# A change to a kernel

A Trainium2 kernel in raw Bass. Each change is traced through the code before it is run; then its result is given, and at the end why.

## The inputs

From the reference program:

~~~python
D_MODEL = 2048
BATCH = 1
SEQ = 256
DEPTH = 1
N_BRANCH = 4
BRANCH_WIDTH = D_MODEL // 4
LRU_WIDTH = BRANCH_WIDTH
LRU_BLOCKS = 8
LRU_BLOCK_DIM = LRU_WIDTH // LRU_BLOCKS
LRU_CONV = 4
LRU_C = 8.0
POOL_WIDTH = BRANCH_WIDTH
POOL_WINDOWS = (2, 4, 8, 16)
POOL_GROUPS = 4
POOL_GROUP_DIM = POOL_WIDTH // POOL_GROUPS
SCONV_WIDTH = BRANCH_WIDTH
SCONV_K = 3
ATTN_HEADS = 8
HEAD_DIM = BRANCH_WIDTH // ATTN_HEADS
ATTN_WIDTH = ATTN_HEADS * HEAD_DIM
Q_BLOCK = 128
D_FF = 4 * D_MODEL
EPS = 1e-6
IN_SIZES = (LRU_WIDTH, POOL_WIDTH, 3 * SCONV_WIDTH, 3 * ATTN_WIDTH, ATTN_HEADS, N_BRANCH * D_MODEL)
N_IN = sum(IN_SIZES)
MIX_WIDTH = D_MODEL // 2
N_BRANCHES = 3
CHUNK = 128
GM_WIDTH = MIX_WIDTH
GM_GROUP_CH = 128
GM_GROUPS = GM_WIDTH // GM_GROUP_CH
S5_WIDTH = MIX_WIDTH
S5_GROUP_CH = 16
S5_GROUPS = S5_WIDTH // S5_GROUP_CH
S5_STATE = 64
DT_MIN = 1e-3
DT_MAX = 1e-1
SB_WIDTH = MIX_WIDTH
SB_HEAD_DIM = 128
SB_HEADS = SB_WIDTH // SB_HEAD_DIM
SB_BLOCK = 128
def setup_inputs(seed=0):
    out = dict(first_inputs(seed))
    for name, value in second_inputs(seed + 1).items():
        if name != "x":
            out[name + "_2"] = value
    return out
def setup_inputs(seed=0):
    import zlib
    import numpy as np
    out = dict(_drawn_inputs(seed))
    spreads = {}
    factors = {'lru_br': 32.478,
     'lru_bi': 22.932,
     'q_norm_g': 4.41,
     'k_norm_g': 4.533,
     'norm1_g_2': 2.731,
     'b_gate_2': 4.159,
     'gm_norm_g_2': 8.0,
     'gm_b_s_2': 3.024,
     's5_lambda_re_2': 64.0,
     's5_lambda_im_2': 64.0,
     's5_log_dt_2': 64.0,
     's5_b_re_2': 64.0,
     's5_b_im_2': 64.0,
     's5_c_re_2': 64.0,
     's5_c_im_2': 64.0,
     's5_b_glu_2': 64.0,
     'norm2_g_2': 5.715}
    for name, (base, spread) in spreads.items():
        noise = np.random.default_rng([zlib.crc32(name.encode()), seed]).standard_normal(out[name].shape)
        drawn = base * np.exp(spread * noise) if base else spread * noise
        out[name] = __import__('jax').numpy.asarray(drawn.astype(out[name].dtype))
    for name, factor in factors.items():
        out[name] = (out[name] * factor).astype(out[name].dtype)
    return out
~~~

## The kernel

This version passes the check below. Parts that the changes do not touch are left out, as marked.

~~~python
import concourse.bass as bass
from concourse import mybir
from contextlib import ExitStack
F32 = mybir.dt.float32
F32R = mybir.dt.float32r
ACT = mybir.ActivationFunctionType
ALU = mybir.AluOpType
AX = mybir.AxisListType.X
P = 128
T = 256
NT = T // P
D = 2048
# ... lines 13 to 20 left out
SL = 1024
# ... lines 22 to 29 left out
def build(nc, A, out):
    with ExitStack() as ctx:
        def sb(name, shape, dt=F32):
            return ctx.enter_context(nc.sbuf_tensor(name, shape, dt))
        sems = {}
        def S(name):
            if name not in sems:
                sems[name] = ctx.enter_context(nc.semaphore(name))
            return sems[name]
        raw = sb("raw", [P, RING, UK * CH])
        whi = sb("whi", [P, RING, UK * CH], F32R)
        wlo = sb("wlo", [P, RING, UK * CH], F32R)
        XH = sb("XH", [P, KD, T], F32R)
        XL = sb("XL", [P, KD, T], F32R)
        NY = 24
        with nc.sbuf_tensor("Z", [P, 2 * NY * T], F32) as Z:
            pass
# ... lines 47 to 60 stand in the diff
        qg = sb("qg", [P, 2, 64])
        wf = sb("wf", [P, KD, 8])
        wfh = sb("wfh", [P, KD, 8], F32R)
        wfl = sb("wfl", [P, KD, 8], F32R)
        banks = ctx.enter_context(nc.psum_tensor("banks", [P, 8, CH], F32))
        PA = [[banks[:, 2 * b + t, :] for t in range(NT)] for b in range(2)]
        PU = [banks[:, 4 + t, :] for t in range(NT)]
        PT = [banks[:, 6 + t, :] for t in range(NT)]
# ... lines 69 to 90 left out
        def slot(t, i, n=1):
            return t[:, SL * i:SL * (i + n)]
# ... lines 93 to 96 left out
        X = tok(slot(W, 0, 4), D)
        XO = tok(slot(W, 10, 4), D)
        GB = slot(W, 8, 2)
        VG = slot(Z, 0)[0:64, 258:386]
        HB = [slot(W, 4 + i) for i in range(2)]
        B = 32
        M = tok(slot(W, 6, 4), D)
        TMP = [tok(slot(W, 10 + i)) for i in range(2)]
        ST = [tok(slot(W, i)) for i in range(2)]
        GT = [tok(slot(G, k)) for k in range(4)]
# ... lines 107 to 121 left out
        def prods1(n):
            return [Chunk(wb[k], CH * n, 2, "Y", 4 * k, "dve", ("prod", n, k)) for k in range(4)]
# ... lines 124 to 127 left out
        def prods2(n):
            return [Chunk(wb2[k], CH * n, 4, "Y", 8 * k, "dve", ("prod", n, k)) for k in (2, 0, 1)]
        glu = [Chunk(wglu, CH * h, 4, "Y", 8, "act", ("glu", h)) for h in range(2)]
# ... lines 131 to 166 left out
            return j * 16 + (u0[b, "m"] + 8)
        def chunk0(b):
            return NF * blocks.index(b)
        def yready(b, k):
            return S(f"y{b}{k}_ready")
# ... lines 172 to 178 stand in the diff
        P_X, P_P, P_Q = (ft(slot(W, i)) for i in (8, 9, 10))
# ... lines 180 to 186 stand in the diff
        QT2, KT2 = ft(slot(W, 9, 2)), ft(slot(W, 11, 2))
        A_E, A_W = slot(W, 13)[:, 0:384], slot(W, 13)[:, 384:768]
        VT, GV, GU = tok(slot(Z, 0, 2), 1024), tok(slot(Z, 6, 2), 1024), tok(slot(W, 0, 2), 1024)
        GMG = slot(W, 11)
        BT = [slot(Z, 2 + r).rearrange("p (i c) -> p i c", i=8) for r in range(2)]
        CT = [slot(Z, 8 + r).rearrange("p (i c) -> p i c", i=8) for r in range(2)]
        GW = slot(G, 3).rearrange("p (g c) -> p g c", g=8)
        BPAD = [slot(W, 4 + r) for r in range(2)]
        CPAD = [slot(W, 9 + r) for r in range(2)]
        BSRC = slot(Z, 10).rearrange("p (r j h) -> p r j h", r=2, j=32)
        CSRC = slot(Z, 4).rearrange("p (r i q) -> p r i q", r=2, i=8)
        GWSRC = slot(Z, 6).rearrange("p (g s) -> p g s", g=8)
        PLO = slot(Z, 11)[:, 0:256].rearrange("p (r k j) -> p r k j", r=2, k=4)
        PHI = slot(W, 13)[:, 768:1024].rearrange("p (r k j) -> p r k j", r=2, k=4)
        D_S, D_C, D_N = (slot(Z, 5)[:, 288 * i:288 * i + 288] for i in range(3))
# ... lines 202 to 214 stand in the diff
        S5Q, S5D, HQ2, HD2, GQ = 26, 5, 70, 5, 110
        S5_TILES = 32
        GLUQ = [8, 9, 11, 12]
        n_a = {b: u0[b, "b"] - u0[b, "a"] for b in blocks}
        BQ = [6 + 2 * n for n in range(10)]
        MT_SRC = [(m, i) for m in (CPAD[0], CPAD[1], BPAD[0], BPAD[1], slot(Z, 6)) for i in range(2)]
        MT_DST = [slot(m, j)[:, CH * i:CH * i + CH] for m, j in ((Z, 8), (Z, 9), (Z, 2), (Z, 3), (G, 3)) for i in range(2)]
        TURN1 = [("q", 17), ("k", 25), ("xa", 36), ("xp", 44), ("gc", 52), ("xc", 60), ("gb", 68)]
        TURN1_DST = {"q": slot(Z, 4), "k": slot(Z, 5), "xa": slot(W, 2), "xp": slot(W, 8), "gc": slot(W, 11),
                     "xc": slot(W, 12), "gb": slot(W, 2)}
        MB = [slot(Z, 6), slot(Z, 0)]
# ... lines 226 to 228 left out
        TBANK = {2: PT[0]}
        sbase = {2: 0}
        YN = {(1, 0): 1, (1, 1): 1, (1, 2): 1, (1, 3): 4, (2, 0): 4, (2, 1): 4, (2, 2): 8}
        def bias_buf(n, k):
            if n == 0:
                return slot(W, 9, 2)[:, CH * k:CH * k + CH]
            return slot(W, 12)[:, CH * ((3 * n + k) % 2):CH * ((3 * n + k) % 2) + CH]
# ... lines 236 to 265 left out
        def x_pair(q, i):
            if q in turned_pairs:
                return HB[1][:, 2 * T * (i % 2):2 * T * (i % 2) + 2 * T]
            return PT[q % 2]
        def merged_pair(q, i):
            if q in turned_pairs:
                return M[:, i % 2, CH * (i // 2):CH * (i // 2) + CH]
            return PT[q % 2]
# ... lines 274 to 283 left out
        OUT_PARTS = [("dve", 1, 0, 0, SL), ("act", 1, 0, SL, D), ("dve", 2, 1, 0, 704), ("act", 2, 1, 1408, D), ("dve", 3, 1, 704, 1408)]
# ... lines 285 to 287 left out
        def _(sp_):
# ... lines 289 to 293 left out
            def tables():
                for j in range(S5_TILES):
                    yield S5Q + S5D * (j // 2) - (0 if j % 2 else 3) if j >= NTAB else 6 + j
                    if j == 0:
                        sp_.wait_ge(S("tables_saved"), 32 * S5_TILES // TG)
                    if j >= NTAB:
                        sp_.wait_ge(S("s5_state_ready"), j - NTAB + 1)
                    sp_.dma_start(TAB[j % NTAB], A["tables"][j]).then_inc(S(f"table_in{j % NTAB}"), 16)
# ... lines 302 to 335 left out
        def _(pool):
            count = [0]
            def chain(ins):
                count[0] += 1
# ... lines 340 to 351 stand in the diff
                    (SM, ALU.is_gt, NEG, 0, 1, -1), (S01, ALU.is_gt, 0.0, 0, 1, -1)):
                chain(nc.gpsimd.affine_select(out=m[:, :], in_=m[:, :], compare_op=op, fill=fill, base=base,
                                              pattern=[[step, m.shape[1]]], channel_multiplier=cm))
            nc.gpsimd.memset(NONE[:, :], -1.0).then_inc(S("masks_ready"), 1)
            va, vb = slot(Z, 0)[:, 0:P], slot(Z, 0)[:, P:2 * P]
            ld = slot(Z, 0)[:, 2 * P:2 * P + 2]
# ... lines 358 to 371 left out
            def block1():
# ... lines 373 to 376 left out
                chain(nc.gpsimd.memset(slot(G, 0), 0.0))
                for w, name in enumerate(("lru_wr", "lru_wi")):
                    for half in range(2):
                        pool.dma_start(bd[64 * half:64 * half + 64, w, :, 64 * half:64 * half + 64],
# ... lines 381 to 390 stand in the diff
                pool.wait_ge(S("vA_ready"), 1)
                pool.wait_ge(used, mlp_base(1, NF - 1))
                bsrc = BSRC
                for r, name in enumerate(("s5_b_re_2", "s5_b_im_2")):
# ... lines 395 to 403 left out
                nc.gpsimd.affine_select(out=gw, in_=gw, compare_op=ALU.is_ge, fill=0.0, base=0,
                                        pattern=[[0, 8], [-1, P]], channel_multiplier=1).then_inc(S("gm_w_tril"), 1)
                for j in range(S5_TILES):
                    tab, r, state = TAB[j % NTAB], ROT[j % 2], STATE[j % NS]
                    c, s = (tab[:, i].unsqueeze(1).to_broadcast([P, 2, T]) for i in range(2))
                    pool.wait_ge(S("s5_r_ready"), j + 1)
                    if j >= NS:
                        pool.wait_ge(S("s5_read"), j - NS + 1)
                    tt(state, r, c, ALU.mult)
                    chain(tt(STMP, r, s, ALU.mult))
                    tt(state[:, 0], state[:, 0], STMP[:, 1], ALU.subtract)
                    tt(state[:, 1], state[:, 1], STMP[:, 0], ALU.add).then_inc(S("s5_state_ready"), 1)
                    pool.wait_ge(S("s5_state_ready"), j + 1)
# ... lines 417 to 424 left out
            def make_tables():
                ta, tb = slot(W, 10), slot(W, 11)
                pool.wait_ge(S("s5_params_by_dve"), 4)
                for g in range(S5_TILES // TG):
# ... lines 429 to 433 left out
                    for k in range(8):
                        if k in (0, 6, 7):
                            pool.wait_ge(used, mlp_base(1, 1 + 3 * g + (0, 6, 7).index(k)) + 4)
                        n, pw = 1 << k, (PLO if k < 4 else PHI)[:, :, k % 4, TG * g:TG * g + TG]
                        a_ = ta[:, 0:TG * n].rearrange("p (j l) -> p j l", j=TG)
                        b_ = tb[:, 0:TG * n].rearrange("p (j l) -> p j l", j=TG)
                        pc, ps = (pw[:, i].unsqueeze(2).to_broadcast([P, TG, n]) for i in range(2))
                        c0, s0 = c[:, :, 0:n], s[:, :, 0:n]
                        tt(a_, c0, pc, ALU.mult)
                        chain(tt(b_, s0, ps, ALU.mult))
                        chain(tt(c[:, :, n:2 * n], a_, b_, ALU.subtract))
                        tt(a_, c0, ps, ALU.mult)
                        chain(tt(b_, s0, pc, ALU.mult))
                        chain(tt(s[:, :, n:2 * n], a_, b_, ALU.add))
                    for i, m in enumerate(TNEW):
                        pool.dma_start(A["tables"][TG * g:TG * g + TG, :, i, :].rearrange("j p t -> p j t"), m)\
                            .then_inc(S("tables_saved"), 16)
                pool.wait_ge(S("tables_saved"), 32 * S5_TILES // TG)
# ... lines 452 to 487 left out
        def _(act):
            st = {"hi": 0, "sq": 0, "norm": 0, "n": 0}
            def chain(ins):
                st["n"] += 1
                ins.then_inc(S("act_chain"), 1)
                act.wait_ge(S("act_chain"), st["n"])
            def a(out_, in_, f=ACT.Copy, **kw):
                return nc.scalar.activation(out_, in_, f, **kw)
# ... lines 496 to 500 left out
            def hi_upto(n):
                while st["hi"] < n:
                    hi(0, st["hi"])
                    st["hi"] += 1
            def squares(n, need, junk=12):
                act.wait_ge(*need)
                if st["sq"]:
                    act.wait_ge(S("squares"), st["sq"])
                for t in range(NT):
                    a(slot(W, junk)[:, CH * t:CH * t + CH], X[:, t, CH * n:CH * n + CH], ACT.Square,
                      accum_out=sq[:, NCH * t + n:NCH * t + n + 1]).then_inc(S("squares"), 1)
                st["sq"] += NT
            def root():
                rs = RS[st["norm"]]
                st["norm"] += 1
                act.wait_ge(S("mean_square"), st["norm"])
# ... lines 517 to 648 left out
                    a(TDST[b][tag][:, :, P * t:P * t + P], TBANK[b].rearrange("p (f t) -> p f t", t=P),
                      scale=scale).then_inc(S("stage_copied"), 1)
            def lru():
                yield 2
                act.wait_ge(S("wf_in"), 16)
# ... lines 654 to 667 stand in the diff
                    a(L_R[:, f, :], PU[1][:, 0:T], ACT.Exp, scale=-1.0, bias=nbr[:, f:f + 1])
                    a(L_G[:, f, :], PU[1][:, T:2 * T], ACT.Exp, scale=-1.0, bias=nbr[:, 4 + f:5 + f]).then_inc(S("lru_exp"), 1)
                yield LRUQ[3] + 4
                act.wait_ge(S("log_a"), 1)
                a(L_T, L_R, ACT.Tanh)
# ... lines 673 to 679 left out
            def pool_sconv():
                for h in range(2):
                    yield PMQ[h] + 2
                    act.wait_ge(S("pool_mm"), h + 1)
                    for g in range(2):
                        ins = a(P_P[:, 2 * h + g, :], PU[1][:, T * g:T * g + T], scale=pscale[:, 2 * h + g:2 * h + g + 1])
# ... lines 686 to 691 left out
            def attn1():
# ... lines 693 to 697 left out
                for h in range(8):
# ... lines 699 to 704 left out
                    a(p_[:, 0:P], PU[0][:, 0:P], ACT.Exp, bias=mx[:, 0:1], accum_out=rsm[:, 0:1])
                    a(p_[:, P:3 * P], PU[0][:, P:3 * P], ACT.Exp, bias=mx[:, 1:2], accum_out=rsm[:, 1:2]).then_inc(S("p_exp"), 1)
# ... lines 707 to 710 left out
                    a(PTB[h % 2], PT[0][:, 0:3 * P]).then_inc(S("pT_ready"), 1)
                    if h % 2:
# ... lines 713 to 715 left out
                        a(YH[:, 12 + i, :], PT[1][:, T * (i % 2):T * (i % 2) + T]).then_inc(S("y_hi13"), 1)
# ... lines 717 to 731 left out
            def s5a():
                for n in range(10):
                    yield BQ[n] + 2
                    act.wait_ge(S("s5_mT"), n + 1)
                    a(MT_DST[n], PT[1]).then_inc(S("s5_mT_copied"), 1)
                yield S5Q + 87
                act.wait_ge(S("s5_y"), 8)
                a(GS, GS, ACT.Gelu_apprx_tanh).then_inc(S("s5_g"), 1)
                for h in range(2):
                    yield S5Q + 88 + h
                    act.wait_ge(S("s5_g"), 1)
                    a(YH[:, 8 + 4 * h:12 + 4 * h, :], GS[:, 4 * h:4 * h + 4, :]).then_inc(S("s5_g_hi"), 1)
            def attn2():
                for h in range(8):
# ... lines 746 to 748 left out
                    if h:
                        act.wait_ge(S("tri_mm"), h)
                    chain(a(A_E, PT[0][:, 0:384], ACT.Abs))
                    chain(a(A_E, A_E, ACT.Exp, scale=-1.0))
                    a(A_E, A_E, ACT.Ln, bias=1.0).then_inc(S("ln_ready"), 1)
# ... lines 754 to 757 left out
                    act.wait_ge(S("tri_mm"), h + 1)
                    if h:
                        act.wait_ge(S("sb_mm"), h)
                    a(A_W, PT[0][:, 0:384], ACT.Exp).then_inc(S("sb_w"), 1)
                yield q0 + 9
                y_hi(7)
            def y_hi(h):
                act.wait_ge(S("sb_mm"), h + 1)
                a(YH[:, 16 + h, :], PT[1][:, T:2 * T]).then_inc(S("y_hi22"), 1)
            def gmlp():
# ... lines 768 to 777 left out
                for n in range(4):
# ... lines 779 to 782 left out
                    a(YH[:, 2 * n:2 * n + 2, :], PU[n % 2].rearrange("p (k t) -> p k t", t=T)).then_inc(S("y_hi20"), 1)
            def glu_out():
                for i in range(4):
                    yield n_a[2] + GLUQ[i] + 2
                    act.wait_ge(S("glu_T"), i + 1)
                    for kk in range(2):
                        f = 2 * i + kk
                        ins = a(SG[:, f, :], PT[i % 2][:, T * kk:T * kk + T], ACT.Sigmoid, bias=b_glu[:, f:f + 1])
# ... lines 791 to 804 left out
            def mlp(b):
                def moved(j, base, first, n, acc=4):
                    if first == 0:
# ... lines 808 to 810 left out
                    for m in range(first, first + n):
# ... lines 812 to 857 left out
            def last_tile(t):
                for i, (n, tile) in enumerate(LAST_TILES):
                    if tile == t:
                        act.wait_ge(S("last_added"), i + 1)
                        act.wait_ge(S("squares"), st["sq"])
# ... lines 863 to 877 left out
            a(LE, ident[:, 0:20]).then_inc(S("act_warm"), 1)
# ... lines 879 to 906 left out
        def _(dve):
            st = {"lo": 0, "norm": 0, "n": 0, "added": 0}
            tt, ts, stt = nc.vector.tensor_tensor, nc.vector.tensor_scalar, nc.vector.scalar_tensor_tensor
            def chain(ins):
                st["n"] += 1
                ins.then_inc(S("dve_chain"), 1)
                dve.wait_ge(S("dve_chain"), st["n"])
# ... lines 914 to 917 left out
            def lo_upto(n):
                while st["lo"] < n:
                    lo(0, st["lo"])
                    st["lo"] += 1
            def mean_square():
                m = st["norm"]
                st["norm"] += 1
# ... lines 925 to 927 left out
            def inverse_root():
                m = st["norm"] - 1
# ... lines 930 to 943 left out
            def x_lo(b, ph):
                (hi_, lo_), m = ((XH, XL) if ph == "a" else (YH, YL)), norms[b, ph]
                for i, p in enumerate(split_positions(b, ph)):
# ... lines 947 to 952 left out
                    for k in range(UK):
                        kt = UK * i + k
                        ins = stt(lo_[:, kt, :], src[:, T * k:T * k + T], gT[:, KD * m + kt:KD * m + kt + 1],
                                  hi_[:, kt, :].bitcast(F32), ALU.mult, ALU.subtract)
                    ins.then_inc(ts_split, 1)
            def evictions(b):
# ... lines 959 to 962 left out
                for ch in plan[b, "a"] + plan[b, "b"]:
# ... lines 964 to 966 left out
                    if ch.tag[0] == "gate":
# ... lines 968 to 970 left out
                        if n == 0 and k == 0:
                            yield end_of(b, ch) + 6
                            dve.wait_ge(S("s5_state_ready"), 32)
# ... lines 974 to 976 left out
                    elif ch.tag[0] == "prod":
# ... lines 978 to 986 left out
                        else:
                            st["added"] += 1
                            dst = TMP[st["added"] % 2]
                            if st["added"] > 2:
                                dve.wait_ge(S("tmp_added"), st["added"] - 2)
# ... lines 992 to 1002 left out
            def merge_lo(b):
                for i, p in enumerate(merge_positions(b)):
# ... lines 1005 to 1007 left out
                    tt(XL[:, c, :], merged_pair(q, i).rearrange("p (k t) -> p k t", t=T), XH[:, c, :].bitcast(F32),
                       ALU.subtract).then_inc(ts_split, 1)
# ... lines 1010 to 1021 left out
            def y_lo(b, k, kt, n, src, hi_count):
                dve.wait_ge(S(f"y_hi{b}{k}"), hi_count)
                tt(YL[:, kt:kt + n, :], src, YH[:, kt:kt + n, :].bitcast(F32), ALU.subtract).then_inc(yready(b, k), 1)
            def vectors():
                yield 6
                dve.wait_ge(S("vectors_in"), 16 * 13)
                vb3 = slot(Z, 0)[64:96, P:2 * P].rearrange("p (g e) -> p g e", g=2)
                nc.vector.tensor_copy(vb3, slot(Z, 0)[64:96, 2 * P:2 * P + 2].unsqueeze(2).to_broadcast([32, 2, 64]))\
# ... lines 1030 to 1032 left out
                chain(nc.vector.tensor_copy(vA, PT[0][:, 0:P]))
                nc.vector.tensor_copy(vB, PT[0][:, P:P + 96])
                ts(odd, even, -1.0, 1.0, ALU.mult, ALU.add).then_inc(S("vA_ready"), 1)
            def lru():
                yield 6
                dve.wait_ge(S("wf_hi"), 1)
                tt(wfl[:, :, :], wf[:, :, :], wfh[:, :, :].bitcast(F32), ALU.subtract).then_inc(S("wf_split"), 1)
# ... lines 1040 to 1044 left out
                for t in range(NT):
                    stt(LZ[:, 8 * t:8 * t + 8], PU[1][:, 8 * t:8 * t + 8], RS[0][:, t:t + 1], fb, ALU.mult, ALU.add)
# ... lines 1047 to 1054 left out
                chain(ts(LH, LQ, 2.0 / 17, None, ALU.mult))
                for c in (15, 13, 11, 9, 7, 5, 3):
                    if c in (15, 7):
                        yield 15 if c == 15 else 16
                    chain(stt(LH, LH, 2.0 / c, LQ, ALU.add, ALU.mult))
# ... lines 1060 to 1065 stand in the diff
                    x, u_ = L_X[:, f, :], L_U[:, f, :]
                    chain(ts(u_, x, conv_w[:, 12 + f:13 + f], conv_b[:, f:f + 1], ALU.mult, ALU.add))
                    for k in (2, 1, 0):
                        s = 3 - k
                        ins = stt(u_[:, s:T], x[:, 0:T - s], conv_w[:, 4 * k + f:4 * k + f + 1], u_[:, s:T], ALU.mult, ALU.add)
# ... lines 1071 to 1100 left out
            def pool():
                yield 49
                dve.wait_ge(S("sel_ready"), 1)
# ... lines 1104 to 1111 left out
                for g in range(4):
# ... lines 1113 to 1117 left out
                    tt(x[:, 0:win - 1], w_[:, 0:win - 1], x[:, 0:win - 1], ALU.subtract)
                    ins = stt(x[:, win - 1:T], w_[:, win - 1:T], 1.0 / win, x[:, win - 1:T], ALU.mult, ALU.subtract)
# ... lines 1120 to 1145 left out
            def attn1():
                for i, (m, f) in enumerate(((Q1, 1.0 / 8), (K1, 1.0))):
# ... lines 1148 to 1150 left out
                    flat = slot(W, 11 + i).rearrange("p (g e) -> p g e", e=64)
                    sq = slot(W, 3)
                    chain(tt(sq, slot(W, 11 + i), slot(W, 11 + i), ALU.mult))
# ... lines 1154 to 1161 left out
                    chain(tt(flat, flat, r16.unsqueeze(2).to_broadcast([P, 16, 64]), ALU.mult))
                    yield 16 + 8 * i
                    tt(flat, flat, qg[:, i, :].unsqueeze(1).to_broadcast([P, 16, 64]), ALU.mult).then_inc(S("qk_normed"), 1)
                for h in range(8):
# ... lines 1166 to 1170 left out
                    nc.vector.tensor_reduce(mx[:, 0:1], PU[0][:, 0:P], AX, ALU.max)
                    chain(nc.vector.tensor_reduce(mx[:, 1:2], PU[0][:, P:3 * P], AX, ALU.max))
# ... lines 1173 to 1179 left out
                    if h % 2:
                        yield q0 + 8
                        i = h // 2
                        y_lo(1, 3, 12 + i, 1, PT[1][:, T * (i % 2):T * (i % 2) + T].unsqueeze(1), i + 1)
            def s5_params():
# ... lines 1185 to 1196 left out
                chain(ts(D_N, D_N, magic, None, ALU.subtract))
# ... lines 1198 to 1230 left out
            def s5():
# ... lines 1232 to 1259 left out
                for j in range(32):
# ... lines 1261 to 1267 left out
                    dve.wait_ge(S(f"table_in{j % NTAB}"), 16 * (j // NTAB + 1))
# ... lines 1269 to 1272 left out
                    if j >= 2:
                        dve.wait_ge(S("s5_state_ready"), j - 1)
# ... lines 1275 to 1280 left out
            def skip(i):
                dve.wait_ge(S("s5_read"), 4 * i + 4)
                stt(GS[:, i, :], XI[:, i, :], s5_d[:, i:i + 1], PT[1][:, 0:T], ALU.mult, ALU.add).then_inc(S("s5_y"), 1)
            def attn2():
                for h in range(8):
# ... lines 1286 to 1290 left out
                    tt(A_E[:, 2 * P:3 * P], A_E[:, 2 * P:3 * P], S01[:, :], ALU.mult).then_inc(S("sp_ready"), 1)
# ... lines 1292 to 1319 left out
            def s5_g_lo():
                for h in range(2):
                    yield S5Q + 89 + h
                    dve.wait_ge(S("s5_g_hi"), h + 1)
                    tt(YL[:, 8 + 4 * h:12 + 4 * h, :], GS[:, 4 * h:4 * h + 4, :],
                       YH[:, 8 + 4 * h:12 + 4 * h, :].bitcast(F32), ALU.subtract).then_inc(S("s5_g_split"), 1)
# ... lines 1326 to 1333 left out
            def mlp(b):
# ... lines 1335 to 1383 left out
                if b != blocks[-1]:
                    dve.wait_ge(S("tables_saved"), 32 * S5_TILES // TG)
                hidden_lo(NF - 1, 1)
                st["lo"] = mlp_base(b, NF - 1)
# ... lines 1388 to 1451 left out
        def _(pe):
            st = {"norm": 0, "sb": 0, "s5_out": 0}
            def mm(out_, l, r, start=True, stop=True, **kw):
                return nc.tensor.matmul(out_, l, r, start=start, stop=stop, **kw)
            def tr(out_, in_):
                return nc.tensor.transpose(out_, in_, ident[:, :])
            def unit(base, i, lh, ll, kt, acc, first, last, tiles=range(NT)):
                pe.wait_ge(lo_done, base + (i + 1))
                for k in range(UK):
                    for t in tiles:
                        for n, (l, w) in enumerate(((lh, whi), (lh, wlo), (ll, whi))):
                            ins = mm(acc[t], l[:, kt + k, P * t:P * t + P], w[:, i % RING, CH * k:CH * k + CH],
                                     start=first and k == 0 and n == 0, stop=last and k == UK - 1 and n == 2)
# ... lines 1465 to 1471 left out
            def pair(r, src, c0):
                for k in range(UK):
                    for t in range(NT):
                        ins = tr(PT[r][:, T * k + P * t:T * k + P * t + P], src[:, t, c0 + P * k:c0 + P * k + P])
                ins.then_inc(ts_ready, 1)
            def gains():
                yield 2
                pe.wait_ge(S("gains_in"), 16 * 3)
                nc.tensor.transpose(PA[1][0][:, KD:5 * KD], VG, ident[0:64, 0:64]).then_inc(S("gains_T"), 1)
# ... lines 1481 to 1492 left out
            def vectors():
                yield 7
                pe.wait_ge(S("masks_ready"), 1)
                pe.wait_ge(S("dt_rows"), 1)
                pe.wait_ge(ts_split, ts0[1] + 8)
                tr(PT[0][:, 0:P], slot(Z, 0)[:, 0:P])
                nc.tensor.transpose(PT[0][:, P:P + 96], slot(Z, 0)[0:96, P:2 * P], ident[0:96, 0:96])\
# ... lines 1500 to 1512 left out
            def lru():
                yield 7
                pe.wait_ge(S("wf_split"), 1)
                for k in range(KD):
                    for n, (x, w) in enumerate(((XH, wfh), (XH, wfl), (XL, wfh))):
                        ins = mm(PU[1][0:8, 0:T], w[:, k, :], x[:, k, :], start=k == 0 and n == 0,
                                 stop=k == KD - 1 and n == 2)
                ins.then_inc(S("forget_mm"), 1)
# ... lines 1521 to 1527 stand in the diff
                pe.wait_ge(S("masks_ready"), 1)
                mm(PU[1][0:8, 0:T], LS[:, 0:8], UP[:, :])
                mm(PU[1][0:8, P:T], LS[:, 8:16], UP[:, 0:P], start=False, skip_group_check=True).then_inc(S("forget_mm"), 1)
                for f in range(4):
                    yield LRUQ[f]
                    pe.wait_ge(S("lru_u"), 1)
                    pe.wait_ge(S("small1_in"), 16 * 5)
# ... lines 1535 to 1541 stand in the diff
                for h in range(2):
                    yield PMQ[h]
                    pe.wait_ge(S("pool_done"), 1)
                    pe.wait_ge(S("lru_exp"), 4)
                    if h:
                        pe.wait_ge(S("pool_scaled"), 1)
# ... lines 1548 to 1569 stand in the diff
                    q0 = HQ1 + 5 * h
                    if h == 0:
                        yield q0
                        attn1_scores(0)
                    yield q0 + 4
# ... lines 1575 to 1577 left out
                    for i in range(3):
                        ins = tr(PT[0][:, P * i:P * i + P], PB[h % 2][:, P * i:P * i + P])
# ... lines 1580 to 1589 left out
                    y = PT[1][o:o + 64, T * (i % 2):T * (i % 2) + T]
                    mm(y, V1[:, 0, 64 * h:64 * h + 64], PTB[h % 2][:, 0:T])
                    mm(y[:, P:T], V1[:, 1, 64 * h:64 * h + 64], PTB[h % 2][:, T:3 * P], start=False,
                       skip_group_check=True)\
                        .then_inc(S("attn_mm"), 1)
            def s5():
                for n in range(10):
# ... lines 1597 to 1605 left out
                    for f in range(4):
                        ins = tr(PT[1][:, P * f:P * f + P], src[:, CH * i + P * f:CH * i + P * f + P])
                    ins.then_inc(S("s5_mT"), 1)
            def s5_in():
                for m in range(16):
                    yield S5Q + S5D * m
                    i, c0 = m // 2, 64 * (m % 2)
# ... lines 1613 to 1616 left out
                        pe.wait_ge(S("s5_r_ready"), 2 * m)
                    for r in range(2):
                        for e in range(2):
                            c = c0 + 32 * e
                            ins = mm(PU[e][:, T * r:T * r + T], BT[r][c:c + 32, i, :], XI[c:c + 32, i, :],
# ... lines 1622 to 1644 stand in the diff
                    q0 = HQ2 + HD2 * h
                    yield q0
                    if h == 0:
                        pe.wait_ge(S("stage_copied"), sbase[2] + 12)
                        pe.wait_ge(S("masks_ready"), 1)
                    else:
                        pe.wait_ge(S("sb_w"), h)
                    mm(z[:, 0:T], KT2[:, h, 0:P], QT2[:, h, :])
                    mm(z[:, T:3 * P], KT2[:, h, P:T], QT2[:, h, P:T], start=False, skip_group_check=True)\
                        .then_inc(S("z_mm"), 1)
                    if h:
                        yield q0 + 1
                        product(h - 1)
# ... lines 1658 to 1668 stand in the diff
                pe.wait_ge(S("sb_w"), h + 1)
                pe.wait_ge(evict["act"], find[(2, "v", h // 4)].evicted)
                if h:
                    pe.wait_ge(yready(2, 2), h)
                if st["s5_out"] >= 4:
                    pe.wait_ge(S("s5_y"), st["s5_out"] // 4)
                y = PT[1][:, T:2 * T]
                mm(y, VT[:, 0, P * h:P * h + P], A_W[:, 0:T])
                mm(y[:, P:T], VT[:, 1, P * h:P * h + P], A_W[:, T:3 * P], start=False,
                   skip_group_check=True).then_inc(S("sb_mm"), 1)
                st["sb"] = h + 1
            def gmlp():
                for n in range(4):
# ... lines 1682 to 1686 left out
                    for g in range(4):
                        ins = mm(PU[n % 2][:, P * g:P * g + P], GW[:, g0 + g, :], GV[:, t, P * (g0 + g):P * (g0 + g) + P])
                    ins.then_inc(S("gm_mixed"), 1)
                for n in range(4):
# ... lines 1691 to 1694 left out
                    for k in range(UK):
                        for t in range(NT):
                            ins = tr(PU[n % 2][:, T * k + P * t:T * k + P * t + P],
                                     GU[:, t, P * (2 * n + k):P * (2 * n + k) + P])
                    ins.then_inc(S("gm_T"), 1)
            def glu_out():
                for i in range(4):
# ... lines 1702 to 1707 left out
                    for k in range(UK):
                        for t in range(NT):
                            ins = tr(PT[i % 2][:, T * k + P * t:T * k + P * t + P],
# ... lines 1711 to 1728 left out
            def mlp(b):
# ... lines 1730 to 1739 left out
                def body(j):
# ... lines 1741 to 1743 left out
                    for i in range(8):
                        unit(base, i, YH, YL, UK * i, PU, i == 0, i == 7)
# ... lines 1746 to 1770 left out
            def warm(n):
                for _ in range(n):
                    mm(PU[0][:, 0:P], ident[:, :], ident[:, :])
# ... lines 1774 to 1778 left out
            nc.tensor.transpose(PA[1][0][:, 0:KD], VG[0:KD], ident[0:KD, 0:KD]).then_inc(S("gains_T"), 1)
            pairs[0].upto(-1)
            warm(6)
            for b in blocks:
                gens = pairs + [Steps(g) for g in ((
                    [vectors(), lru(), attn1()] if b == 1 else [stage_transposes(b), s5(), s5_in(), s5_out(), attn2(), gmlp(), glu_out()])
# ... lines 1785 to 1833 left out
~~~

## The check

Each version is built for the chip and then run in the instruction-level simulator with its race detector on. The run must end, and the outputs must be finite and agree with the reference within bounds. A version can fail by a data race, a semaphore race, a deadlock, NaN or inf, wrong values, a read of memory that it has not written, or a refusal by the build. The simulator fills memory that was never written with NaN and refuses most reads of bytes that still belong to an earlier tile.

## Change 1, to the kernel above

~~~diff
--- before.py
+++ after.py
@@ -47,14 +47,17 @@
         Y = sb("Y", [P, 2 * NY * T], F32R)
         YH = Y[:, 0:NY * T].rearrange("p (k t) -> p k t", t=T)
         YL = Y[:, NY * T:2 * NY * T].rearrange("p (k t) -> p k t", t=T)
-        G = sb("G", [P, 4 * SL])
+        with nc.sbuf_tensor("G", [P, 4 * SL], F32) as G:
+            pass
+        GR = sb("GR", [P, 4 * SL], F32R)
         NA = 14
         W = sb("W", [P, NA * SL])
-        ident = sb("ident", [P, P])
+        identR = sb("identR", [P, P], F32R)
+        ident = identR[:, :].bitcast(F32)
         UP = sb("UP", [P, T])
         NLOW = sb("NLOW", [P, P])
-        CM = sb("CM", [P, P])
-        SM = sb("SM", [P, P])
+        CM = sb("CM", [P, P], F32R)
+        SM = sb("SM", [P, P], F32R)
         S01 = sb("S01", [P, P])
         NONE = sb("NONE", [P, P])
         small = sb("small", [P, 464])
@@ -172,7 +175,8 @@
         QT1, KT1 = ft(slot(Z, 4)), ft(slot(Z, 5))
         PB = [slot(Z, 10)[:, 384 * i:384 * i + 384] for i in range(2)]
         PTB = [slot(Z, 11)[:, 384 * i:384 * i + 384] for i in range(2)]
-        CUMT = slot(Z, 10)[0:8, 768:1024]
+        FLOG = slot(Z, 10)[0:8, 0:256]
+        CUM = slot(Y, 10)[:, 768:1024]
         LZ, LE, LH, LQ, LS = (slot(Z, 11)[:, 768 + 20 * i:788 + 20 * i] for i in range(5))
         Q1, K1, V1 = (tok(slot(W, i)) for i in (11, 12, 13))
         L_X, L_U, L_R, L_G, L_T, L_A = (ft(slot(W, i)) for i in (2, 3, 4, 5, 6, 7))
@@ -180,7 +184,7 @@
         S_C, S_Y, S_B = (ft(slot(W, i)) for i in (11, 12, 2))
         BD = slot(G, 0).rearrange("p (w f c) -> p w f c", w=2, f=4)
         PW = slot(G, 1)[:, 0:512].rearrange("p (g j) -> p g j", g=4)
-        SEL = slot(G, 2)[0:8, :].rearrange("p (h c) -> p h c", h=8)
+        SEL = slot(GR, 2).rearrange("p (h c) -> p h c", h=8)
         CNT = slot(G, 3)[:, 0:16]
         LRUQ, PMQ, HQ1 = [48, 57, 66, 75], [78, 81], 30
         XI, GS, SG = ft(slot(W, 2, 2)), ft(slot(W, 4, 2)), ft(slot(W, 2, 2))
@@ -202,13 +206,14 @@
         D_DT, D_X, D_TH, D_R, D_I = (slot(Z, 5)[:, 864 + 32 * i:896 + 32 * i] for i in range(5))
         D_D, D_U, D_V = (slot(Z, 11)[:, 256 + 32 * i:288 + 32 * i] for i in range(3))
         BTMP = slot(Z, 11)[:, 512:1024]
-        NTAB, TG = 5, 8
+        NTAB, TG = 4, 8
         TAB = [G[:, 512 * i:512 * i + 512].rearrange("p (r t) -> p r t", r=2) for i in range(NTAB)]
         TNEW = [slot(G, 2 * r, 2).rearrange("p (j t) -> p j t", t=T) for r in range(2)]
         ROT = [slot(W, 7)[:, 512 * i:512 * i + 512].rearrange("p (r t) -> p r t", r=2) for i in range(2)]
         D2 = slot(W, 6)[:, 512:1024].rearrange("p (r t) -> p r t", r=2)
         STATE = [m.rearrange("p (r t) -> p r t", r=2) for m in (
-            slot(Z, 5)[:, 512:1024], slot(Z, 11)[:, 512:1024], slot(W, 8)[:, 0:512], slot(G, 2)[:, 512:1024])]
+            slot(W, 8)[:, 0:512], slot(W, 6)[:, 0:512], slot(Z, 5)[:, 512:1024], slot(Z, 11)[:, 512:1024],
+            slot(G, 2)[:, 0:512], slot(G, 2)[:, 512:1024])]
         NS = len(STATE)
         STMP = slot(W, 8)[:, 512:1024].rearrange("p (r t) -> p r t", r=2)
         PARQ = 104
@@ -340,12 +345,12 @@
                 ins.then_inc(S("pool_chain"), 1)
                 pool.wait_ge(S("pool_chain"), count[0])
             tt = nc.gpsimd.tensor_tensor
-            chain(nc.gpsimd.memset(ident[:, :], 0.0))
-            nc.gpsimd.affine_select(out=ident[:, :], in_=ident[:, :], compare_op=ALU.not_equal, fill=1.0, base=0,
+            chain(nc.gpsimd.memset(ident, 0.0))
+            nc.gpsimd.affine_select(out=identR[:, :], in_=identR[:, :], compare_op=ALU.not_equal, fill=1.0, base=0,
                                     pattern=[[-1, P]], channel_multiplier=1).then_inc(S("ident_ready"), 1)
             pool.dma_start(wf[:, :, :], w_in[:, :, FCOL:FCOL + 8]).then_inc(S("wf_in"), 16)
             for m, v in ((UP, 1.0), (NLOW, -1.0), (CM, 0.0), (SM, 0.0), (S01, 1.0)):
-                chain(nc.gpsimd.memset(m[:, :], v))
+                chain(nc.gpsimd.memset(m[:, :].bitcast(F32) if m in (CM, SM) else m[:, :], v))
             for m, op, fill, base, step, cm in (
                     (UP, ALU.is_ge, 0.0, 0, 1, -1),
                     (NLOW, ALU.is_ge, 0.0, 0, -1, 1), (CM, ALU.is_ge, NEG, 0, -1, 1),
@@ -381,10 +386,11 @@
                                        A[name][0].rearrange("(f a) i j -> a i f j", a=2)[half]).then_inc(S("small1_in"), 16)
                 pool.dma_start(slot(G, 1)[:, 0:512].rearrange("p (g j) -> p g j", g=4),
                                A["pool_w"][0].rearrange("g i j -> i g j")).then_inc(S("small1_in"), 16)
-                sel = slot(G, 2)[0:8, :].rearrange("p (h c) -> p h c", h=8)
-                chain(nc.gpsimd.memset(sel, 0.0))
-                chain(nc.gpsimd.affine_select(out=sel, in_=sel, compare_op=ALU.not_equal, fill=-1.0, base=0,
-                                              pattern=[[-1, 8], [0, P]], channel_multiplier=1))
+                chain(nc.gpsimd.memset(CUM.bitcast(F32), 0.0))
+                chain(nc.gpsimd.memset(SEL.bitcast(F32), 0.0))
+                for first in (0, -32):
+                    chain(nc.gpsimd.affine_select(out=SEL, in_=SEL, compare_op=ALU.not_equal, fill=-1.0, base=first,
+                                                  pattern=[[-1, 8], [0, P]], channel_multiplier=1))
                 nc.gpsimd.iota(slot(G, 3)[:, 0:16], [[1, 16]], base=1, channel_multiplier=0,
                                allow_small_or_imprecise_dtypes=True).then_inc(S("sel_ready"), 1)
             def block2():
@@ -654,14 +660,15 @@
                 a(wfh[:, :, :], wf[:, :, :]).then_inc(S("wf_hi"), 1)
                 yield 8
                 act.wait_ge(S("forget_mm"), 1)
-                a(CUMT, PU[1][0:8, 0:T]).then_inc(S("forget_copied"), 1)
+                a(FLOG, PU[1][0:8, 0:T]).then_inc(S("forget_copied"), 1)
                 yield 11
                 act.wait_ge(S("z_ready"), 1)
                 chain(a(LE, LZ, ACT.Abs))
                 a(LE, LE, ACT.Exp, scale=-1.0).then_inc(S("z_exp"), 1)
                 yield 19
                 act.wait_ge(S("forget_mm"), 3)
-                a(CUMT, PU[1][0:8, 0:T]).then_inc(S("forget_copied"), 1)
+                act.wait_ge(S("sel_ready"), 1)
+                a(CUM[0:8], PU[1][0:8, 0:T]).then_inc(S("forget_copied"), 1)
                 for f in range(4):
                     yield LRUQ[f] + 2
                     act.wait_ge(S("lru_mm"), f + 1)
@@ -1060,6 +1067,9 @@
                 chain(stt(LH, LH, 2.0, LE, ALU.add, ALU.mult))
                 chain(stt(LS, LZ, 0.0, LH, ALU.min, ALU.subtract))
                 ts(LS[:, 16:20], LS[:, 16:20], 8.0, None, ALU.mult).then_inc(S("log_f"), 1)
+                yield 19
+                dve.wait_ge(S("forget_copied"), 2)
+                tt(CUM[32:40], PU[1][0:8, 0:T], CUM[0:8].bitcast(F32), ALU.subtract).then_inc(S("cum_split"), 1)
                 for f in range(4):
                     yield 41 + f
                     dve.wait_ge(S("stage_turned"), 3)
@@ -1521,7 +1531,7 @@
                 yield 9
                 pe.wait_ge(S("forget_copied"), 1)
                 for t in range(NT):
-                    ins = nc.tensor.transpose(PU[1][:, 8 * t:8 * t + 8], CUMT[:, P * t:P * t + P], ident[0:8, 0:8])
+                    ins = nc.tensor.transpose(PU[1][:, 8 * t:8 * t + 8], FLOG[:, P * t:P * t + P], ident[0:8, 0:8])
                 ins.then_inc(S("forget_mm"), 1)
                 yield 17
                 pe.wait_ge(S("log_f"), 1)
@@ -1535,7 +1545,7 @@
                     if f:
                         pe.wait_ge(S("lru_exp"), f)
                     else:
-                        pe.wait_ge(S("forget_copied"), 2)
+                        pe.wait_ge(S("cum_split"), 1)
                     for w in range(2):
                         ins = mm(PU[1][:, T * w:T * w + T], BD[:, w, f, :], L_U[:, f, :])
                     ins.then_inc(S("lru_mm"), 1)
@@ -1548,22 +1558,24 @@
                     for g in range(2):
                         ins = mm(PU[1][:, T * g:T * g + T], PW[:, 2 * h + g, :], P_X[:, 2 * h + g, :])
                     ins.then_inc(S("pool_mm"), 1)
+            def diagonal(s):
+                return s.rearrange("p (b c) -> p b c", c=P)[:, 0:3:2, :]
             def attn1_scores(h):
                 o, i = 64 * (h % 2), h // 2
                 s = PU[0]
                 if h == 0:
                     pe.wait_ge(S("stage_turned"), 2)
-                    pe.wait_ge(S("forget_copied"), 2)
                     pe.wait_ge(S("sel_ready"), 1)
+                    pe.wait_ge(S("masks_ready"), 1)
+                    pe.wait_ge(S("cum_split"), 1)
                 else:
                     pe.wait_ge(S("p_exp"), h)
                 kw = dict(start=False, stop=True, skip_group_check=True)
-                mm(s[:, 0:P], QT1[o:o + 64, i, 0:P], KT1[o:o + 64, i, 0:P])
-                mm(s[:, P:3 * P], QT1[o:o + 64, i, P:T], KT1[o:o + 64, i, :], **kw)
-                mm(s[:, 0:P], ident[:, :], CM[:, :], **kw)
-                mm(s[:, 2 * P:3 * P], ident[:, :], CM[:, :], **kw)
-                mm(s[:, 0:P], SEL[:, h, :], CUMT[:, 0:P], **kw)
-                mm(s[:, P:3 * P], SEL[:, h, :], CUMT[:, :], **kw)\
+                mm(s[:, 0:P], SEL[:, h, :], CUM[:, 0:P])
+                mm(s[:, P:3 * P], SEL[:, h, :], CUM, **kw)
+                mm(diagonal(s), identR[:, :], CM[:, :].unsqueeze(1).to_broadcast([P, 2, P]), **kw)
+                mm(s[:, 0:P], QT1[o:o + 64, i, 0:P], KT1[o:o + 64, i, 0:P], **kw)
+                mm(s[:, P:3 * P], QT1[o:o + 64, i, P:T], KT1[o:o + 64, i, :], **kw)\
                     .then_inc(S("scored"), 1)
             def attn1():
                 for h in range(8):
@@ -1622,23 +1634,22 @@
                                      tile_position=(c, 0))
                     ins.then_inc(S("bu_mm"), 2)
             def s5_out():
-                for m in range(16):
-                    yield S5Q + S5D * m + 8
-                    i, c0 = m // 2, 64 * (m % 2)
-                    pe.wait_ge(S("s5_state_ready"), 2 * m + 2)
-                    if m == 0:
+                for i in range(8):
+                    yield S5Q + 2 * S5D * i + 13
+                    pe.wait_ge(S("s5_state_ready"), 4 * i + 4)
+                    if i == 0:
                         pe.wait_ge(S("s5_mT_copied"), 10)
-                    if m % 2 == 0 and i:
+                    else:
                         pe.wait_ge(S("s5_y"), i)
                     if st["sb"]:
                         pe.wait_ge(yready(2, 2), st["sb"])
                     for r in range(2):
-                        for e in range(2):
-                            c = c0 + 32 * e
-                            ins = mm(PT[1][c:c + 32, 0:T], CT[r][:, i, c:c + 32], STATE[(2 * m + e) % NS][:, r, :],
+                        for e in range(4):
+                            c = 32 * e
+                            ins = mm(PT[1][c:c + 32, 0:T], CT[r][:, i, c:c + 32], STATE[(4 * i + e) % NS][:, r, :],
                                      start=r == 0, stop=r == 1, tile_position=(0, c), skip_group_check=True)
-                    ins.then_inc(S("s5_read"), 2)
-                    st["s5_out"] = 2 * m + 2
+                    ins.then_inc(S("s5_read"), 4)
+                    st["s5_out"] = 4 * i + 4
             def attn2():
                 z = PT[0]
                 for h in range(8):
@@ -1658,11 +1669,10 @@
                     yield q0 + 3
                     pe.wait_ge(S("sp_ready"), h + 1)
                     kw = dict(start=False, stop=True, skip_group_check=True)
+                    mm(diagonal(z), identR[:, :], SM[:, :].unsqueeze(1).to_broadcast([P, 2, P]), **kw)
                     mm(z[:, 0:T], NLOW[:, :], A_E[:, 0:T], **kw)
                     mm(z[:, P:T], NONE[:, :], A_E[:, T:3 * P], **kw)
-                    mm(z[:, T:3 * P], NLOW[:, :], A_E[:, T:3 * P], **kw)
-                    mm(z[:, 0:P], ident[:, :], SM[:, :], **kw)
-                    mm(z[:, T:3 * P], ident[:, :], SM[:, :], **kw).then_inc(S("tri_mm"), 1)
+                    mm(z[:, T:3 * P], NLOW[:, :], A_E[:, T:3 * P], **kw).then_inc(S("tri_mm"), 1)
                 yield q0 + 6
                 product(7)
             def product(h):
~~~

### Trace

**Step 1. Hunks, in order.**
1. `G` becomes a released F32 name, and `GR` (F32R) is allocated next. `ident` becomes an F32 view of `identR`; `CM` and `SM` become F32R. No size grows.
2. `CUMT` splits into `FLOG` = Z slot 10, partitions 0:8, columns 0:256, and `CUM` = Y slot 10, 128 partitions, columns 768:1024.
3. `SEL` becomes all partitions of GR slot 2.
4. `NTAB` goes 5 to 4. `STATE` goes from 4 to 6 buffers: W8, W6, Z5, Z11, G2 low, G2 high.
5. Pool: the ident and mask builders change dtype; `CUM` is zeroed; `SEL` gets two diagonals.
6. ACT: `FLOG` copy, `sel_ready` wait, `CUM[0:8]` copy.
7. DVE: `CUM[32:40]` is written at position 19, incrementing `cum_split`.
8. PE: transposes read `FLOG`; the f=0 wait becomes `cum_split`; attn1 scores are reordered, with `diagonal`.
9. PE: `s5_out` runs in 8 groups of 4 states. attn2's mask is one matmul, moved first.

**Step 2. Aliases.** G is entered and left before `GR` is allocated at equal size, the same construction as Z and Y, so both names cover the same bytes. `ident` is now an AP; `ident[:, :]`, `ident[0:64, 0:64]` and `ident[:, 0:20]` still slice it. The affine_select on `identR` writes the whole tile after the chained memset. CM and SM are likewise fully rewritten as F32R.

**Step 3. Does SEL select the right rows?** The value is base + p - h. Base 0 fills -1 at p = h; base -32 fills it at p = 32 + h. For h=0 these are rows 0 and 32; for h=3, rows 3 and 35; for h=7, rows 7 and 39. Each select keeps the rest, and each is chained. The product is then -(CUM[h] + CUM[32+h]), which is minus high minus remainder, matching the old -CUMT[h] in value.

**Step 4. Are the other 112 rows of CUM written before the K=128 matmul?** `chain(nc.gpsimd.memset(CUM.bitcast(F32), 0.0))` covers all 128 partitions, and `sel_ready` is incremented only after later chained work. ACT waits `sel_ready` before `CUM[0:8]`. DVE waits `forget_copied` 2, which follows that copy. PE waits `sel_ready` and `cum_split`. No NaN row remains. Those rows are zeros written through an F32 view and read as F32R; zero is exact, but whether the builder demands an F32R producer is not printed, and the Trainium skill does not say.

**Step 5. DVE split operands.** `tt(CUM[32:40], PU[1][0:8, 0:T], CUM[0:8].bitcast(F32), ...)` has one PSUM input and one SBUF input, 8 partitions, with the output in SBUF at partition 32. The Trainium skill's PSUM page limits VectorE to one PSUM tensor input, and that is kept. The two-SBUF-input hang needs two SBUF tensors, so it does not arise.

**Step 6. Bank PU[1].** ACT's copy ends before DVE reads, through `forget_copied` 2. PE's next printed write there is lru f=0, which waits `cum_split` 1. Later f and pool_mm follow lru_exp. No same-bank overlap is left among these.

**Step 7. Can position 19 lock up?** DVE makes `log_f` at 16; PE at 17 makes `forget_mm` 3; ACT at 19 copies; DVE at 19 then waits. No edge points backwards. ACT's new `sel_ready` wait depends on Pool's block1 preamble, lines 373-376, left out. The printed rest of block1 waits on nothing but its own chain. This wait comes earlier than PE's old one at 30, so a hidden late wait would matter.

**Step 8. FLOG against PB[0] (Z10 columns 0:384).** PE transposes FLOG at 9. PB for h=0 can be made only after `scored`, which PE issues after those transposes, in order. CUM columns 768:1024 lie past PB[1]'s end at 768. YL tile 15 ends at column 10240, the start of slot 10, so block 1's y writes stay clear.

**Step 9. attn1 accumulation.** The first matmul starts the bank on 0:P and clears bits over the whole 2 KiB bank. The second, with start=False, overwrites P:3P and sets bits. `diagonal` views 512 columns as 4 blocks and `0:3:2` gives blocks 0 and 2, columns 0:128 and 256:384, the old mask places. The moving operand is [P,2,P], the same 256 elements. QK then adds over both ranges. Both operands are F32R in the new matmuls and both F32 in QK. `masks_ready` is now waited for before CM.

**Step 10. attn2.** Here z = PT[0]; blocks 0 and 2 match old 0:P and T:3P. `sp_ready` still precedes, so the ACT reads of z are over. `tri_mm` moves to the last matmul. The addition order changes, and the mask is now one F32R matmul.

**Step 11. Tables.** TAB 0..3 occupy G columns 0:2048; G2 low, formerly TAB 4, is a state buffer, and GW stays in G3. Reload j waits for state count j-3: j=4 waits 1, j=17 waits 14, j=31 waits 28. That count implies both Pool's and DVE's reads of table j-4 are over.

**Step 12. Six states against groups of four.** Group i waits for count 4i+4 at relative position 10i+13. State 6 needs `s5_read` 1, from group 0. State 10 needs 5, from group 1 at 23. Does an earlier PE step need state 10? The input matmul m=6 at 30 waits `r_ready` 12, hence r 11, hence count 10, states 0..9. m=7 at 35 needs count 12, hence read 6, from group 1 at 23, already issued. Correction to the premise: 23 is before both, so the slack is larger than first put. For m=15 at 75: count 28, state 27, read 22, group 5 at 63. The last state, 31, needs read 26, group 6 at 73; group 7 at 83 needs it. There is no cycle.

**Step 13. Which state does each quadrant read?** Old: j = 2m+e at c = 64(m%2)+32e, so c = 32(j%4). New: j = 4i+e at c = 32e. Equal. i=0 reads buffers 0..3; i=1 reads 4,5,0,1; i=7 reads 28%6=4, 5, 0, 1. Each start at r=0 clears only its quadrant, and r=1 adds there.

**Step 14. PT[1] sharing.** Group i waits `s5_y` i and `yready(2,2)`. product at 81 sees s5_out 20 and waits `s5_y` 5, as before; at 86 it sees 20, where the old value 22 also gave 5. skip(i) waits 4i+4, produced at the same position as before.

**Step 15. New homes.** W6[0:512] is the new state buffer: D2 starts at 512, ROT is W7, XI and GS are W2..5. Its last reader is group 7. M's first chunk covers W6[0:512] and W8[0:512] together, and W8 already held state 30. G2 held state 31 and now holds 28 and 29, read by the same group. The guards of those overwrites and earlier W6 uses are partly left out. Starting with W8 at j=0 adds no touch of that slot ahead of the `s5_r_ready` wait that STMP, its other half, already stands behind.

**Step 16. Weighing.** No fault closes on printed lines. The riskiest new access is the K=128 read of CUM, closed by the whole-tile memset with `act.wait_ge(S("sel_ready"), 1)` and `cum_split`. Residual risks are W6's hidden users and an F32R producer check. The forecast is a pass.

Verdict before the run: it passes the check (chance of passing: 77 in 100).

### Result

The version passed the check. It also gave the right result on a Trainium2 chip.

## Why change 1 passed

A near version failed with a data race:

~~~text
RaceCondition: Single-core race (core 0)
WRITE(Y) without proper synchronization with prior op WRITE(Z) which is Pool instruction #401, but this WRITE is only synchronized with Pool instructions through #400.
Prior Instruction I-2266 :  PL TensorTensor wait:S[s5_read]>=25 out=[dt.float32@Z_set+5632:[[12288, 128], [1, 512]]] in=[dt.float32@W_set+7168:[[14336, 128], [1, 512]], dt.float32@G_set+1024:[[4096, 128], [0, 2], [1, 256]]] op=AluOpType.mult 
Current Instruction I-4471 : ACT Activation wait:S[sb_mm]>=7 out=[dt.float32r@Y_set+5632:[[12288, 128], [1, 256]]] in=[dt.float32@banks_set+3840:[[4096, 128], [1, 256]], 0, 1, 0] func=ActivationFunctionType.Copy  update:S[y_hi22]++1
~~~

From that version to this one (the hunks that bear on the fault; 13 others are left out):

~~~diff
--- before.py
+++ after.py
@@ -209,6 +213,6 @@
         D2 = slot(W, 6)[:, 512:1024].rearrange("p (r t) -> p r t", r=2)
         STATE = [m.rearrange("p (r t) -> p r t", r=2) for m in (
-            slot(Z, 5)[:, 512:1024], slot(Z, 11)[:, 512:1024], slot(W, 8)[:, 0:512], slot(G, 2)[:, 512:1024],
-            slot(G, 2)[:, 0:512], slot(W, 6)[:, 0:512])]
+            slot(W, 8)[:, 0:512], slot(W, 6)[:, 0:512], slot(Z, 5)[:, 512:1024], slot(Z, 11)[:, 512:1024],
+            slot(G, 2)[:, 0:512], slot(G, 2)[:, 512:1024])]
         NS = len(STATE)
         STMP = slot(W, 8)[:, 512:1024].rearrange("p (r t) -> p r t", r=2)
~~~

The weak place is the life of `slot(Z, 5)[:, 512:1024]` as a state buffer. Its columns start at 5632 = 22 · 256, the first column of `YH[:, 22]`, which `y_hi(6)` writes after `sb_mm` 7.

With `NS` = 6, the near version listed Z5 first, so j = 0, 6, ..., 30 wrote it. The message names j = 30: `s5_read` >= 25 = 30 − 6 + 1, output Z+5632. Its ACT write to Y+5632 waits only `sb_mm` >= 7 and is ordered through Pool #400, one short of #401. On PE, `product(6)` stands at 70 + 35 + 1 = 106, while the last `s5_out` group, which waits for state count 32, stands at 26 + 70 + 13 = 109. So `sb_mm` 7 does not cover state 30.

The passing version lists `slot(W, 8)[:, 0:512], slot(W, 6)[:, 0:512]` first. States 30 and 31 go there; Z5 and Z11 last hold 26 and 27. Group 6, at 99, executes `pe.wait_ge(S("s5_state_ready"), 4 * i + 4)` with value 28 and reads them before `product(6)`. Z11's columns likewise begin `YL[:, 22]`.

The deciding rule, from the code and the message: a buffer's last state must be written and read before the semaphore that admits its next writer. How #400 was covered rests on lines left out.

The trace in hindsight. The aliases, `SEL` rows, `CUM` zero rows and group waits recount correctly. But the deciding place was never opened: step 15 followed the last tenants of W6, W8 and G2, not Z5 and Z11, whose bytes `YH[:, 22]` and `YL[:, 22]` take over. Steps 12 and 13 held the needed numbers (group 6 waits 28; states 30 and 31 fall in buffers 0 and 1) without setting them against `y_hi`. The run settles the doubts of steps 4, 7 and 15: the build accepts the zeros written through an F32 view, the `sel_ready` wait does not lock, and W6's hidden users do not race. Steps 7 and 15 rested partly on left-out lines.

To carry over. When a change lengthens or reorders a ring of buffers that alias later outputs, compute the last index each buffer holds and check that the next writer's wait covers that index's write and read.
